# A change to a kernel

A Trainium2 kernel in raw Bass. Each change is traced through the code before it is run; then its result is given, and at the end why.

## The inputs

From the reference program:

~~~python
D_MODEL = 1024
BATCH = 1
SEQ = 512
DEPTH = 1
N_HEADS = 8
QK_NOPE_DIM = 64
QK_ROPE_DIM = 32
V_HEAD_DIM = 64
Q_LORA_RANK = 256
KV_LORA_RANK = 128
ATTN_WIDTH = N_HEADS * V_HEAD_DIM
CONV_WIDTH = 512
CONV_K = 3
N_BRANCH = 2
BRANCH_WIDTH = 512
D_FF = 2816
N_SUB = 3
ROPE_THETA = 10000.0
Q_BLOCK = 128
EPS = 1e-6
IN_COLS = Q_LORA_RANK + KV_LORA_RANK + QK_ROPE_DIM + 3 * CONV_WIDTH + N_BRANCH * D_MODEL
GRID_W = 64
CTX_LEN = 256
D_FOURIER = 256
FOURIER_GROUPS = 4
D_CONV = 256
CONV_WIDTH_2 = 31
N_NA_HEADS = 8
NA_HEAD_DIM = 64
D_NA = N_NA_HEADS * NA_HEAD_DIM
WIN_ROWS = 8
WIN_COLS = 16
QKV_START = D_FOURIER + 2 * D_CONV
KV_START = QKV_START + D_NA
D_IN = QKV_START + 3 * D_NA
D_MIX = D_FOURIER + D_CONV + D_NA
D_FF_2 = 4 * D_MODEL
N_MOD = 6
RMS_EPS = 1e-6
LN_EPS = 1e-5
_drawn_inputs = setup_inputs
def setup_inputs(seed=0):
    out = dict(first_inputs(seed))
    for name, value in second_inputs(seed + 1).items():
        if name != "x":
            out[name + "_2"] = value
    return out
def setup_inputs(seed=0):
    import zlib
    import numpy as np
    out = dict(_drawn_inputs(seed))
    spreads = {}
    factors = {'b_ada': 2.979,
     'q_a_norm': 8.0,
     'kv_a_norm': 8.0,
     'q_norm_nope': 8.0,
     'k_norm_nope': 8.0,
     'q_norm_rope': 8.0,
     'k_norm_rope': 8.0,
     'norm1_g_2': 4.511,
     'conv_dw_b_2': 30.781,
     'conv_norm_g_2': 20.909,
     'conv_norm_b_2': 49.707,
     'conv_pw_b_2': 44.007,
     'na_rpb_2': 8.0,
     'norm2_g_2': 3.664}
    for name, (base, spread) in spreads.items():
        noise = np.random.default_rng([zlib.crc32(name.encode()), seed]).standard_normal(out[name].shape)
        drawn = base * np.exp(spread * noise) if base else spread * noise
        out[name] = __import__('jax').numpy.asarray(drawn.astype(out[name].dtype))
    for name, factor in factors.items():
        out[name] = (out[name] * factor).astype(out[name].dtype)
    return out
~~~

## The kernel

This version passes the check below. Parts that the changes do not touch are left out, as marked.

~~~python
import numpy as np
import concourse.bass as bass
from concourse import mybir
from contextlib import ExitStack, contextmanager
F32 = mybir.dt.float32
F32R = mybir.dt.float32r
I32 = mybir.dt.int32
ALU = mybir.AluOpType
ACT = mybir.ActivationFunctionType
AX = mybir.AxisListType
P = 128
D = 1024
KC = D // P
S = 512
TT = S // P
CTX = 256
FF = 2816
EPS, LN_EPS = 1e-6, 1e-5
H = 8
DN, DR, DV = 64, 32, 64
DQ = DN + DR
QR, KR = 256, 128
CW, CK = 512, 3
COLS, ROWS = 64, 8
WIN = 16
QC = 16
KW = 32
NEAR = (0, QC // 2, QC // 2 + WIN, 2 * WIN)
VARIANT = (0, 1, 1, 2)
RPB_R, RPB_C = 2 * ROWS - 1, 2 * WIN - 1
SPAN = (ROWS - 1) * RPB_C + KW + WIN
BIAS_BANKS = (2, 3, 5)
SPAN_IN = SPAN - SPAN % 16
CW2, CK2 = 256, 31
PAD2 = CK2 // 2
DH = 64
# ... lines 37 to 40 left out
RING = 4
LEAD = 3
STRIP = KC * P
GEM = 256
GEM_RING = 4
# ... lines 46 to 48 left out
U_FFN0 = 0
U_LATENT = U_FFN0 + FFN_STRIPS
U_CONV = U_LATENT + 4
U_GATE = U_CONV + 12
U_BRANCH = U_GATE + 16
U_OUT = U_BRANCH + KC
# ... lines 55 to 57 left out
U_OUT2 = U_IN2 + 18
U_MLP = U_OUT2 + KC
MLP_PARTS = 4
STRIPS = U_MLP + MLP_PARTS * 2 * KC
V_NORM, V_N1G, V_N2G, V_FIN = 0, 24, 32, 40
V_QA, V_KVA, V_DWB, V_LNG, V_LNB, V_PWB, V_CONV, V_ROWS = 48, 50, 51, 53, 55, 57, 59, 71
C_1, C_2, C_CTX = 0, 8, 16
M_2, M_CTX, M_COLS = 72, 120, 136
A_1, A_2, A_CTX, A_COLS = 0, 24, 40, 48
class Tally:
    def __init__(self, sem):
        self.sem, self.n, self.it, self.per, self.start = sem, 0, None, 0, 0
    def enter(self, it, per):
        self.it, self.per, self.start = it, per, self.n
    def leave(self, times):
        assert self.n == self.start + self.per, (self.sem, self.n, self.start, self.per)
        self.n, self.it = self.start + self.per * times, None
    def add(self, k=1):
        self.n += k
        return self.n if self.it is None else self.it * self.per + self.n
@contextmanager
def loop(eng, times, *tallies):
    if times == 1:
        yield 0
        return
    with eng.Fori(0, times) as it:
        for t, per in tallies:
            t.enter(it, per)
        yield it
        for t, per in tallies:
            t.leave(times)
def block_pair_kernel(nc, a, out):
    with ExitStack() as ctx:
        place = [(nc.sbuf_base + 63) // 64 * 64]
        def sb(name, shape, dt=F32, over=None):
            size = int(np.prod(shape[1:])) * 4
            offset = place[0] if over is None else over
            if over is None:
                place[0] += (size + 63) // 64 * 64
            t = nc.alloc_sbuf_tensor_at(name, shape, dt, offset=offset)
            where[name] = offset
            return t
        where = {}
        X = sb("X", [P, KC * S])
        H_HI = sb("H_HI", [P, KC * S], F32R)
        H_LO = sb("H_LO", [P, KC * S], F32R)
        place[0] += 64
        COL3 = sb("COL3", [P, 2 * CK2])
        CSIL = sb("CSIL", [P, 3 * KC])
        RMS = sb("RMS", [P, 2 * TT])
        A_HI = sb("A_HI", [P, KC * S], F32R)
        A_LO = sb("A_LO", [P, KC * S], F32R)
        RAW = sb("RAW", [P, RING * STRIP])
# ... lines 111 to 117 stand in the diff
        FLIP = sb("FLIP", [P, P])
        SUM32 = sb("SUM32", [P, 32])
        MOD = sb("MOD", [P, M_COLS])
        AMOD = sb("AMOD", [P, A_COLS])
        GHALF = sb("GHALF", [P, 3 * KC])
        CONST = sb("CONST", [P, 4])
        STAT = sb("STAT", [P, 256])
        FOLDED = sb("FOLDED", [P, M_COLS * 4])
        SQ = sb("SQ", [P, 2 * S])
        UN = sb("UN", [P, 2 * S])
        NRM = sb("NRM", [P, 4 * S], over=where["SQ"])
# ... lines 129 to 131 left out
        HF = sb("HF", [P, 2 * S], over=where["UN"])
        SSUM = sb("SSUM", [P, S])
# ... lines 134 to 137 left out
        GBUF = sb("GBUF", [P, GEM_RING * KC * GEM], over=scratch)
        GACC = sb("GACC", [P, 2 * GEM], over=scratch + GEM_RING * KC * GEM * 4)
        PBUF = sb("PBUF", [P, 3 * KC * GEM], over=scratch + 35 * 1024)
        GTURN = sb("GTURN", [P, GEM], over=where["GACC"] + 2 * GEM * 4)
        GATES = sb("GATES", [P, 2 * KC * S], over=scratch)
        XV = sb("XV", [P, 4 * S], over=scratch)
# ... lines 144 to 150 left out
        def small_sb(name, shape, dt=F32):
# ... lines 152 to 156 left out
        FREQ = small_sb("FREQ", [P, DR // 2])
# ... lines 158 to 177 left out
        KEYS = S + CTX
# ... lines 179 to 182 left out
        VTC = sb("VTC", [P, 4 * CTX], over=scratch + 52 * 1024)
# ... lines 184 to 190 left out
        ACC = sb("ACC", [P, 2 * S], over=where["A_HI"] + 6 * S * 4)
# ... lines 192 to 197 left out
        BIAS = sb("BIAS", [P, 3 * H * ROWS * KW], over=where["H_HI"])
# ... lines 199 to 204 left out
        PROB2 = sb("PROB2", [P, 4 * S], over=where["SQ"])
        XTOK = sb("XTOK", [P, TT * D], over=where["A_HI"])
# ... lines 207 to 213 stand in the diff
        def sem(name):
            return ctx.enter_context(nc.semaphore(name))
        raw_in = [sem(f"raw_in{i}") for i in range(RING)]
        hi_ready = sem("hi_ready")
        lo_ready = sem("lo_ready")
# ... lines 219 to 229 stand in the diff
        cols_turned = sem("cols_turned")
        cols_ready = sem("cols_ready")
# ... lines 232 to 238 stand in the diff
        stat_ready = sem("stat_ready")
        std_ready = sem("std_ready")
        diag_ready = sem("diag_ready")
        rinv_ready = sem("rinv_ready")
        un_ready = sem("un_ready")
        nhi_ready = sem("nhi_ready")
        h_ready = sem("h_ready")
        silu_ready = sem("silu_ready")
        ahi_ready = sem("ahi_ready")
        alo_ready = sem("alo_ready")
        dve_seq = sem("dve_seq")
        pool_seq = sem("pool_seq")
# ... lines 251 to 320 left out
        def chunk(t, k, n=S):
            return t[:, bass.ds(k * n, n)]
# ... lines 323 to 335 left out
        def window_bank(n):
            b = bank[4 + n % 4][:, :]
# ... lines 338 to 343 stand in the diff
        w2 = [rows_of(a["ffn_w2"][0, f]) for f in range(2)]
        w_in, w_out = rows_of(a["w_in"][0]), rows_of(a["w_out"][0])
        w_branch = rows_of(a["w_branch"][0].rearrange("g k d -> (g k) d"))
        w_ada, ada_2 = rows_of(a["w_ada"][0]), rows_of(a["ada_w_2"][0])
# ... lines 348 to 362 left out
        T_ADA = 9 * D // GEM
        T_2 = T_ADA + 6 * D // GEM
# ... lines 365 to 370 stand in the diff
                dst = strip_of(RAW, slot)[:, 0:src.shape[1] * src.shape[2]]
                sp.wait_ge(lo_ready, u + 1)
                sp.dma_start(dst.rearrange("p (k n) -> p k n", k=src.shape[1]), src).then_inc(raw_in[slot], 16)
            def load_gem(slot, src):
                dst = GBUF[:, slot * KC * GEM:(slot + 1) * KC * GEM].rearrange("p (k n) -> p k n", k=KC)
                sp.dma_start(dst, src).then_inc(gem_in[slot], 16)
# ... lines 377 to 380 left out
            def load_gem_after(slot, seq, src):
                sp.wait_ge(gem_done, seq - (GEM_RING - 1))
                load_gem(slot, src)
            def load_ffn(u, f, seq, w13, w2, src):
                for part, (c0, chunks) in enumerate(FFN_PARTS):
                    ups, tile_up, downs, tile_down = GEM_PLAN[f][part]
                    per = up_turn(ups, chunks)
                    def turn(it, first=0):
                        for j in range(2 * per):
                            col = (it * per + (j // 2 + c0)) * P + (j % 2) * FF
                            if j >= first:
                                load_strip(it * 2 * per + (u + j), (u + j) % RING, w13[:, :, bass.ds(col, P)])
# ... lines 393 to 399 stand in the diff
                        with loop(sp, chunks // per) as it:
                            turn(it)
                    u, seq = u + 2 * chunks, seq + ups
                    for m in range(KC):
                        load_strip(u + m, (u + m) % RING, w2[:, c0:c0 + chunks, m * P:(m + 1) * P])
                        if downs and m in GEM_AFTER:
# ... lines 406 to 443 stand in the diff
            sp.dma_start(FREQ[:, :], a["rope_freq"]).then_inc(head_in, 16)
            sp.dma_start(CAUSAL[:, :], a["causal"]).then_inc(head_in, 16)
            flat = a["na_rpb_2"].rearrange("a h r c -> (a h r c)")
# ... lines 447 to 497 left out
            sp.wait_ge(out_done, 16 * TT)
        @block.gpsimd
        def _(pool):
            pool.memset(IDENT[:, :], 0.0).then_inc(pool_seq, 1)
            pool.memset(ONES[:, :], 1.0).then_inc(const_ready, 1)
# ... lines 503 to 539 stand in the diff
            def wait_strip(u):
                pe.wait_ge(lo_ready, u + (1 + RING))
                pe.wait_ge(bank_free, u + 1)
# ... lines 543 to 559 left out
            def strips(u0, count, hi, lo, chunks=KC, n=S, each=None):
                with loop(pe, count // RING) as it:
                    for j in range(RING):
                        strip(it * RING + (u0 + j), (u0 + j) % RING, hi, lo, chunks, n, each=each if j == 0 else None)
            def first_strips(u0, hi, lo, each):
# ... lines 565 to 567 left out
                for k in range(KC):
# ... lines 569 to 573 left out
                    pe.wait_ge(each[2], each[3] + k + 1)
                    for s, cut in zip(slots, at):
# ... lines 576 to 581 stand in the diff
                strips(u0 + RING, count - RING, hi, lo)
            sq, sq_last, diag = Tally(sq_used), Tally(sq_ready), Tally(diag_ready)
            h, nhi, alo = Tally(h_ready), Tally(nhi_ready), Tally(alo_ready)
            h.n = alo.n = 2
            pe.sem_inc(strip_done, RING)
            def keep_warm(count, b=7):
                for _ in range(count):
                    pe.matmul(bank[b][:, 0:P], IDENT[:, :], ONES[:, :], start=True, stop=True)
            def stat(b=4, warm=4):
                pe.wait_ge(sq_used, sq.add(KC - 1))
                for t in range(TT):
                    pe.matmul(bank[b][:, t:t + 1], SSUM[:, t * P:(t + 1) * P], ONES[:, 0:1], start=t == 0, stop=False)
                keep_warm(warm)
                pe.wait_ge(sq_ready, sq_last.add(KC))
                for t in range(TT):
                    mm = pe.matmul(bank[b][:, t:t + 1], SQ[:, S + t * P:S + (t + 1) * P], ONES[:, 0:1], start=False, stop=t == TT - 1)
                mm.then_inc(stat_ready, 1)
# ... lines 599 to 605 left out
            def fold(c0, c1, tiles):
                pe.wait_ge(gem_done, tiles)
                for r in range(4):
                    mm = pe.matmul(bank[5][32 * r:32 * r + 32, c0:c1], SUM32[:, :],
                                   FOLDED[:, 4 * c0 + r:4 * c1:4], start=True, stop=True)
                mm.then_inc(mod_summed, 1)
            def normed():
                return nhi_ready, nhi.add(KC) - KC, h_ready, h.add(KC) - KC
            def widened(chunks):
# ... lines 615 to 621 stand in the diff
                    u += 2 * chunks
                    after_up[i]()
# ... lines 624 to 865 left out
            def turn_back(half):
                for t in range(TT):
                    if t == TT - 1 and half:
                        pe.wait_ge(std_ready, 6)
                    for k in range(4 * half, 4 * half + 4):
                        if t == 0:
                            pe.wait_ge(y_ready, k + 1)
                        mm = pe.transpose(bank[4 - 4 * half + t][:, k % 4 * P:(k % 4 + 1) * P],
                                          YT[:, k * S + t * P:k * S + (t + 1) * P], IDENT[:, :])
# ... lines 875 to 911 stand in the diff
            stat()
            spread()
# ... lines 914 to 920 left out
        def _(act):
# ... lines 922 to 925 left out
            def split_next(u0, it, j):
                u = u0 + j + LEAD
                if not isinstance(it, int) or it * RING + u < STRIPS:
                    split_hi(it * RING + u, u % RING, it + u // RING)
            silu, ahi, un = Tally(silu_ready), Tally(ahi_ready), Tally(un_ready)
            std, nhi, hsum = Tally(stat_ready), Tally(nhi_ready), Tally(head_sum)
            def square(k, j):
                act.activation(SQ[:, j * S:(j + 1) * S], chunk(X, k), ACT.Square).then_inc(sq_ready, 1)
            def token_rms(b=4):
                act.wait_ge(stat_ready, std.add())
                act.activation(RMS[:, 0:TT], bank[b][:, 0:TT], ACT.Sqrt, bias=CONST[:, 0:1], scale=1.0 / D).then_inc(std_ready, 1)
            def norm(shift, between=None):
                for k in range(KC):
                    act.wait_ge(un_ready, un.add())
                    act.activation(chunk(H_HI, k), chunk(NRM, k % 4), ACT.Identity,
                                   bias=MOD[:, shift + k:shift + k + 1]).then_inc(nhi_ready, 1)
# ... lines 942 to 964 stand in the diff
                    for j in range(RING):
                        split_next(u0, it, j)
# ... lines 967 to 988 left out
            def mixer1():
# ... lines 990 to 1037 left out
                def values():
                    for n in range(2 * H, 2 * H + TT, 2):
                        act.wait_ge(turned, n + 1)
                        act.activation(chunk(V, n - 2 * H), bank[4 + n % 4][:, :], ACT.Copy).then_inc(turn_act, 1)
                attend(0, lambda p: (p % TT + 1) * P, PROB, PT,
                       lambda c, src: act.activation(chunk(A_HI, c), src, ACT.Copy), values)
                with loop(act, KC // RING) as it:
                    for j in range(RING):
# ... lines 1046 to 1052 stand in the diff
                    split_next(U_CTX, 0, s)
                    act.wait_ge(strip_done, U_CTX + s + 1 + RING)
                    dst = KT2[:, s * KEYS + S:(s + 1) * KEYS] if s < 4 else chunk(VTC, s - 4, CTX)
                    act.activation(dst, bank[(U_CTX + s) % RING][:, 0:CTX], ACT.Copy).then_inc(bank_free, 1)
# ... lines 1057 to 1107 left out
                def outputs():
                    for i, m in enumerate((2, 3, 0, 1)):
# ... lines 1110 to 1112 left out
                        else:
                            ins = act.activation(chunk(A_HI, m), bank[4 + i][:, :], ACT.Identity,
                                                 bias=COL1[:, V_PWB + m - 2:V_PWB + m - 1])
# ... lines 1116 to 1122 stand in the diff
                for part in range(MLP_PARTS):
                    u = U_MLP + 2 * KC * part
                    with loop(act, KC // RING) as it:
                        for j in range(RING):
                            split_next(u, it, j)
                            act.wait_ge(strip_done, it * RING + (u + j + 1 + RING))
                            act.activation(SG[:, j % 2 * S:(j % 2 + 1) * S], bank[(u + j) % RING][:, :],
                                           ACT.Relu).then_inc(silu_ready, 1)
# ... lines 1131 to 1163 stand in the diff
            norm(48)
            u = U_FFN1
            for i, (_, chunks) in enumerate(FFN_PARTS):
                ffn_up(u, chunks)
                u += 2 * chunks
                if i == 1:
                    act.wait_ge(ctx_in, 16)
                    for t in range(2):
                        act.activation(SQ[:, :], CTOK[:, t * D:(t + 1) * D], ACT.Square,
                                       accum_out=STAT[:, 200 + t:201 + t]).then_inc(ctx_sq, 1)
# ... lines 1174 to 1180 stand in the diff
                        act.wait_ge(ctx_full, k + 1)
                        act.activation(chunk(C_HI, k, CTX), chunk(HF, k % 4, CTX), ACT.Copy).then_inc(chi_ready, 1)
# ... lines 1183 to 1191 left out
        def _(dve):
            seq = Tally(dve_seq)
            def after(ins):
                ins.then_inc(dve_seq, 1)
                dve.wait_ge(dve_seq, seq.add())
            def split_lo(u, slot):
                dve.wait_ge(hi_ready, u + 1)
                dve.tensor_tensor(strip_of(W_LO, slot), strip_of(RAW, slot), strip_of(W_HI, slot).bitcast(F32),
                                  ALU.subtract).then_inc(lo_ready, 1)
            def split_next(u0, it, j, per=RING):
                u = u0 + j + LEAD
                if not isinstance(it, int) or it * per + u < STRIPS:
                    split_lo(it * per + u, u % RING)
            silu, ahi, nhi, std = Tally(silu_ready), Tally(ahi_ready), Tally(nhi_ready), Tally(std_ready)
            hsq, hstd, rinv = Tally(head_sq), Tally(head_std), Tally(rinv_ready)
# ... lines 1207 to 1213 stand in the diff
                for k in range(KC):
                    if k < 2:
# ... lines 1216 to 1228 left out
            def gem_step(slot, seq_no, vec, at, also=None):
                dve.wait_ge(gem_in[slot], gem_of[slot].add(16))
                if not isinstance(seq_no, int) or seq_no:
                    dve.wait_ge(gem_done, seq_no)
# ... lines 1233 to 1239 stand in the diff
                after(dve.tensor_tensor(MOD[:, c0:c1], bank[5][:, c0:c1], COL2[:, bias:bias + c1 - c0], ALU.add))
            def factors(dst, scale, weight):
                return dve.scalar_tensor_tensor(out=AMOD[:, dst:dst + KC], in0=MOD[:, scale:scale + KC], scalar=1.0,
                                                in1=COL1[:, weight:weight + KC], op0=ALU.add, op1=ALU.mult)
# ... lines 1244 to 1254 left out
                def normed(k):
                    if k >= 4:
                        dve.wait_ge(h_ready, start + k - 3)
                    dve.scalar_tensor_tensor(out=chunk(NRM, k % 4), in0=chunk(X, k), scalar=AMOD[:, factor + k:factor + k + 1],
                                             in1=bank[4][:, :], op0=ALU.mult, op1=ALU.mult).then_inc(un_ready, 1)
# ... lines 1260 to 1269 left out
                        between(k // 2)
            def ffn_up(u0, chunks, ups, seq_no, vec, tile, also):
# ... lines 1272 to 1281 stand in the diff
                        dve.wait_ge(strip_done, it * 2 * per + (g + 2 + RING))
                        dve.tensor_tensor(HF[:, p * S:(p + 1) * S], SG[:, p * S:(p + 1) * S], bank[(g + 1) % RING][:, :],
                                          ALU.mult).then_inc(bank_free, 2)
                        split_next(u0, it, 2 * c + 1, 2 * per)
                        dve.wait_ge(ahi_ready, ahi.add())
                        dve.tensor_tensor(chunk(A_LO, it * per + c), HF[:, p * S:(p + 1) * S],
# ... lines 1288 to 1293 stand in the diff
                        split_next(u0, it, j)
                        dve.wait_ge(strip_done, it * RING + (u0 + j + 1 + RING))
# ... lines 1296 to 1610 left out
            def context():
# ... lines 1612 to 1614 left out
                for k in range(KC + 1):
# ... lines 1616 to 1622 left out
                    if k >= 1:
                        dve.wait_ge(chi_ready, k)
                        dve.tensor_tensor(chunk(C_LO, k - 1, CTX), chunk(HF, (k - 1) % 4, CTX),
                                          chunk(C_HI, k - 1, CTX).bitcast(F32), ALU.subtract).then_inc(clo_ready, 1)
# ... lines 1627 to 1643 stand in the diff
            norm(A_1 + 2 * KC, 48)
            ffn(U_FFN1, 1, T_ADA, C_2, 2 * KC, C_CTX, [last_gate, context_rms, second_modulation], [nothing, context, nothing])
# ... lines 1646 to 1662 left out
    turn = 2 * np.pi * np.outer(feat, feat) / DH
    two = np.kron(np.eye(2), np.cos(turn)), np.kron(np.eye(2), np.sin(turn))
    tok = np.arange(S)
    turn = 2 * np.pi * (np.outer(tok, tok) % S) / S
    scale = 1.0 / np.sqrt(S * DH)
# ... lines 1668 to 1693 left out
~~~

## The check

Each version is built for the chip and then run in the instruction-level simulator with its race detector on. The run must end, and the outputs must be finite and agree with the reference within bounds. A version can fail by a data race, a semaphore race, a deadlock, NaN or inf, wrong values, a read of memory that it has not written, or a refusal by the build. The simulator fills memory that was never written with NaN and refuses most reads of bytes that still belong to an earlier tile.

## Change 1, to the kernel above

~~~diff
--- before.py
+++ after.py
@@ -111,7 +111,6 @@
         W_HI = sb("W_HI", [P, RING * STRIP], F32R)
         W_LO = sb("W_LO", [P, RING * STRIP], F32R)
         COL1 = sb("COL1", [P, V_ROWS + 1])
-        CRAW = sb("CRAW", [P, 3 * KC])
         COL2 = sb("COL2", [P, M_CTX])
         IDENT = sb("IDENT", [P, P])
         ONES = sb("ONES", [P, P])
@@ -207,7 +206,10 @@
         ROWS1 = sb("ROWS1", [V_ROWS, P], over=where["A_LO"])
         ROWS2 = sb("ROWS2", [M_CTX, P], over=where["A_LO"] + 512)
         ROWS3 = sb("ROWS3", [2 * CK2, P], over=where["A_LO"] + 1024)
-        GROW = sb("GROW", [1, 3 * GEM], over=where["A_LO"] + 2048)
+        CROW = sb("CROW", [3 * KC, P], over=where["A_LO"] + 1536)
+        GROW = sb("GROW", [P, 2 * GEM], over=where["A_LO"] + 2048)
+        CWIDE = sb("CWIDE", [P, KC * 32], over=where["A_LO"] + 4096)
+        PBUF3 = sb("PBUF3", [P, KC * GEM], over=where["A_LO"] + 8192)
         YT = sb("YT", [P, KC * S], over=where["H_HI"])
         YTOK = sb("YTOK", [P, TT * D], over=where["A_HI"])
         bank = [ctx.enter_context(nc.psum_tensor(f"bank{i}", [P, S], F32)) for i in range(8)]
@@ -219,11 +221,16 @@
         strip_done = sem("strip_done")
         bank_free = sem("bank_free")
         rows_in = sem("rows_in")
-        x_in = sem("x_in")
+        x_in = [sem(f"x_in{i}") for i in range(TT)]
         gem_in = [sem(f"gem_in{i}") for i in range(GEM_RING)]
         gem_done = sem("gem_done")
-        pe_gem_in = [sem(f"pe_gem_in{i}") for i in range(3)]
-        pe_gem_done = sem("pe_gem_done")
+        pe_gem_in = [sem(f"pe_gem_in{i}") for i in range(4)]
+        cwide_zero = sem("cwide_zero")
+        cond_turned = sem("cond_turned")
+        xsq_done = sem("xsq_done")
+        first_raw = [sem(f"first_raw{i}") for i in range(RING)]
+        first_hi = sem("first_hi")
+        first_lo = sem("first_lo")
         grow_ready = sem("grow_ready")
         ident_ready = sem("ident_ready")
         const_ready = sem("const_ready")
@@ -232,7 +239,8 @@
         cond_in = sem("cond_in")
         cond_ready = sem("cond_ready")
         x_turned = sem("x_turned")
-        x_ready = sem("x_ready")
+        x_act = sem("x_act")
+        x_dve = sem("x_dve")
         mod_summed = sem("mod_summed")
         sq_ready = sem("sq_ready")
         sq_used = sem("sq_used")
@@ -338,6 +346,19 @@
             return b if n >= 8 else b.rearrange("p (t f) -> p t f", t=4)
         def strip_of(t, slot):
             return t[:, slot * STRIP:(slot + 1) * STRIP]
+        X_ORDER = (6, 7, 4, 5, 0, 1, 2, 3)
+        X_ACT = (0, 4, 6)
+        def first_tile(k):
+            if k < GEM_RING:
+                return GBUF[:, k * KC * GEM:(k + 1) * KC * GEM]
+            if k < GEM_RING + 3:
+                return PBUF[:, (k - GEM_RING) * KC * GEM:(k - GEM_RING + 1) * KC * GEM]
+            return PBUF3[:, :]
+        first_in = gem_in + pe_gem_in
+        def first_half(t, slot, half):
+            return t[:, slot * STRIP + half * STRIP // 2:slot * STRIP + (half + 1) * STRIP // 2]
+        def shift_and_scale(t, k):
+            return t[:, 0:2 * KC].rearrange("p (s k) -> p s k", s=2)[:, :, k:k + 1]
         def rows_of(w):
             return w.rearrange("(k p) n -> p k n", p=P)
         w13 = [rows_of(a["ffn_w13"][0, f]) for f in range(2)]
@@ -365,6 +386,14 @@
         rpb = nc.dram_tensor("rpb_padded", (2 * WIN + H * RPB_R * RPB_C,), F32, kind="Internal").ap()
         IN2_COLS = [c * P for c in (0, 1, 4, 2, 5, 3)] + [c * P for c in range(6, 18)]
         block = ctx.enter_context(nc.Block())
+        def rows(eng, done, dst, names):
+            at = 0
+            for name in names:
+                v = a[name]
+                flat = v.rearrange(" ".join("abc"[:len(v.shape)]) + " -> (" + " ".join("abc"[:len(v.shape)]) + ")") if len(v.shape) > 1 else v
+                n = int(np.prod(v.shape)) // P
+                eng.dma_start(dst[at:at + n, :], flat.rearrange("(r p) -> r p", p=P)).then_inc(done, 16)
+                at += n
         @block.sync
         def _(sp):
             def load_strip(u, slot, src):
@@ -393,7 +422,7 @@
                             if ups and j % 2 and j // 2 < GEM_RING:
                                 load_gem_after(j // 2, it * GEM_RING + (seq + j // 2), src(tile_up(it, j // 2)))
                     if u == U_FFN0:
-                        turn(0, LEAD)
+                        turn(0, RING)
                         for it in range(1, chunks // per):
                             turn(it)
                     else:
@@ -406,38 +435,28 @@
                             g = GEM_AFTER.index(m)
                             load_gem_after(g, seq + g, src(tile_down(0, g)))
                     u, seq = u + KC, seq + downs
-            def rows(dst, names):
-                at = 0
-                for name in names:
-                    v = a[name]
-                    flat = v.rearrange(" ".join("abc"[:len(v.shape)]) + " -> (" + " ".join("abc"[:len(v.shape)]) + ")") if len(v.shape) > 1 else v
-                    n = int(np.prod(v.shape)) // P
-                    sp.dma_start(dst[at:at + n, :], flat.rearrange("(r p) -> r p", p=P)).then_inc(rows_in, 16)
-                    at += n
             def ada(t):
                 return w_ada[:, :, bass.ds(t * GEM, GEM)]
             def ada2(t):
                 return ada_2[:, :, bass.ds((t - T_ADA) * GEM, GEM)]
-            with nc.allow_non_contiguous_dma(reason="1024 numbers, 8 to a partition"):
-                for i, name in enumerate(("c", "c_2", "c_ctx_2")):
-                    v = a[name] if len(a[name].shape) > 1 else a[name].unsqueeze(0)
-                    sp.dma_start(CRAW[:, i * KC:(i + 1) * KC], v.rearrange("a (k p) -> p (a k)", p=P)).then_inc(cond_in, 16)
-            for t in range(GEM_RING):
-                load_gem(t, ada(t))
-                if t == 1:
-                    rows(ROWS1, ["norm_w", "norm1_g_2", "norm2_g_2", "final_norm_g_2", "q_a_norm", "kv_a_norm", "conv_dw_b_2",
-                                 "conv_norm_g_2", "conv_norm_b_2", "conv_pw_b_2", "conv_w"])
-                    rows(ROWS2, ["b_ada", "ada_b_2"])
-                    rows(ROWS3, ["conv_dw_w_2"])
-                    for i in range(TT):
-                        sp.dma_start(XTOK[:, i * D:(i + 1) * D], a["x"][0, i * P:(i + 1) * P, :]).then_inc(x_in, 16)
-                else:
-                    i = (0, None, 1, 2)[t]
-                    sp.dma_start(PBUF[:, i * KC * GEM:(i + 1) * KC * GEM].rearrange("p (k n) -> p k n", k=KC),
-                                 ada(5 + i)).then_inc(pe_gem_in[i], 16)
-            load_gem_after(0, GEM_RING, ada(GEM_RING))
-            for j in range(LEAD):
-                load_strip(U_FFN0 + j, j, w13[0][:, :, j // 2 * P + j % 2 * FF:j // 2 * P + j % 2 * FF + P])
+            def load_chunk(k):
+                tile = first_tile(k).rearrange("p (k s n) -> p k s n", k=KC, s=2)
+                for i in range(2):
+                    sp.dma_start(tile[:, :, i, :], w_ada[:, :, i * D + k * P:i * D + (k + 1) * P]).then_inc(first_in[k], 16)
+            def load_halves(half):
+                for j in range(RING):
+                    src = w13[0][:, half * KC // 2:(half + 1) * KC // 2, j // 2 * P + j % 2 * FF:j // 2 * P + j % 2 * FF + P]
+                    sp.dma_start(first_half(RAW, j, half).rearrange("p (k n) -> p k n", k=KC // 2),
+                                 src).then_inc((first_raw, raw_in)[half][j], 16)
+            for i in range(TT):
+                sp.dma_start(XTOK[:, i * D:(i + 1) * D], a["x"][0, i * P:(i + 1) * P, :]).then_inc(x_in[i], 16)
+            load_chunk(0)
+            load_halves(0)
+            for k in range(1, 4):
+                load_chunk(k)
+            load_halves(1)
+            for k in range(4, KC):
+                load_chunk(k)
             load_ffn(U_FFN0, 0, 8, w13[0], w2[0], ada)
             with nc.allow_non_contiguous_dma(reason="512 positions, one to a partition"):
                 sp.dma_start(POS[:, :], a["positions"].rearrange("a (t p) -> p (a t)", p=P)).then_inc(head_in, 16)
@@ -503,37 +522,35 @@
             pool.memset(CONST[:, 0:1], EPS).then_inc(const_ready, 1)
             pool.memset(CONST[:, 1:2], LN_EPS).then_inc(const_ready, 1)
             pool.memset(RPB[:, H * SPAN_IN:], 0.0)
-            pool.memset(SSUM[:, :], 0.0).then_inc(pool_seq, 1)
+            pool.memset(CWIDE[:, :], 0.0).then_inc(cwide_zero, 1)
             pool.wait_ge(pool_seq, 1)
             pool.affine_select(out=IDENT[:, :], in_=IDENT[:, :], compare_op=ALU.not_equal, fill=1.0, base=0,
                                pattern=[[-1, P]], channel_multiplier=1).then_inc(ident_ready, 1)
             pool.wait_ge(ident_ready, 1)
             pool.tensor_tensor(SUM32[:, :], IDENT[:, 0:32], IDENT[:, 32:64], ALU.add).then_inc(pool_seq, 1)
             for i in (2, 3):
-                pool.wait_ge(pool_seq, i + 1)
+                pool.wait_ge(pool_seq, i)
                 pool.tensor_tensor(SUM32[:, :], SUM32[:, :], IDENT[:, 32 * i:32 * i + 32], ALU.add).then_inc(pool_seq, 1)
-            pool.wait_ge(pool_seq, 5)
+            pool.wait_ge(pool_seq, 4)
             pool.sem_inc(const_ready, 1)
             pool.memset(FLIP[:, :], 0.0).then_inc(pool_seq, 1)
-            pool.wait_ge(pool_seq, 6)
+            pool.wait_ge(pool_seq, 5)
             pool.affine_select(out=FLIP[:, :], in_=FLIP[:, :], compare_op=ALU.not_equal, fill=1.0, base=1 - P,
                                pattern=[[1, P]], channel_multiplier=1).then_inc(flip_ready, 1)
             sq, seq = Tally(sq_ready), Tally(pool_seq)
-            seq.n = 6
+            seq.n = 5
             def sum_squares(clear):
                 if clear:
                     pool.wait_ge(stat_ready, clear)
-                    pool.memset(SSUM[:, :], 0.0).then_inc(pool_seq, 1)
-                    seq.add()
-                pool.wait_ge(pool_seq, seq.n)
+                pool.memset(SSUM[:, :], 0.0).then_inc(pool_seq, 1)
+                pool.wait_ge(pool_seq, seq.add())
                 for k in range(KC - 1):
                     pool.wait_ge(sq_ready, sq.add())
                     pool.tensor_tensor(SSUM[:, :], SSUM[:, :], SQ[:, k % 2 * S:(k % 2 + 1) * S], ALU.add).then_inc(pool_seq, 1)
                     pool.wait_ge(pool_seq, seq.add())
                     pool.sem_inc(sq_used, 1)
                 sq.add()
-            sum_squares(0)
-            for norms in range(1, 6):
+            for norms in range(5):
                 sum_squares(norms)
         @block.tensor
         def _(pe):
@@ -576,6 +593,29 @@
                         mm = pe.matmul(bank[s][:, :], W_HI[:, cut], chunk(lo, k), start=False, stop=k == KC - 1)
                         if k == KC - 1:
                             mm.then_inc(strip_done, 1)
+            def begin(u0, hi, lo, each):
+                for k in range(KC):
+                    if k + 1 < KC:
+                        modulate(k + 1)
+                    if k == 0:
+                        pe.wait_ge(first_hi, RING)
+                    if k == KC // 2:
+                        pe.wait_ge(lo_ready, u0 + RING + RING)
+                    pe.wait_ge(each[0], each[1] + k + 1)
+                    at = [slice(s * STRIP + k * P, s * STRIP + (k + 1) * P) for s in range(RING)]
+                    for s, cut in enumerate(at):
+                        pe.matmul(bank[s][:, :], W_HI[:, cut], chunk(hi, k), start=k == 0, stop=False)
+                    if k + 1 < KC:
+                        turn_modulation(k + 1)
+                    if k == 0:
+                        pe.wait_ge(first_lo, RING)
+                    for s, cut in enumerate(at):
+                        pe.matmul(bank[s][:, :], W_LO[:, cut], chunk(hi, k), start=False, stop=False)
+                    pe.wait_ge(each[2], each[3] + k + 1)
+                    for s, cut in enumerate(at):
+                        mm = pe.matmul(bank[s][:, :], W_HI[:, cut], chunk(lo, k), start=False, stop=k == KC - 1)
+                        if k == KC - 1:
+                            mm.then_inc(strip_done, 1)
             def new_strips(u0, count, hi, lo, each):
                 first_strips(u0, hi, lo, each)
                 strip(u0 + LEAD, (u0 + LEAD) % RING, hi, lo)
@@ -615,7 +655,10 @@
                 return alo_ready, alo.add(chunks) - chunks
             def ffn(u, after_up, after_down):
                 for i, (_, chunks) in enumerate(FFN_PARTS):
-                    if i == 0:
+                    if u == U_FFN0:
+                        begin(u, H_HI, H_LO, normed())
+                        strips(u + RING, 2 * chunks - RING, H_HI, H_LO)
+                    elif i == 0:
                         new_strips(u, 2 * chunks, H_HI, H_LO, normed())
                     else:
                         strips(u, 2 * chunks, H_HI, H_LO)
@@ -875,37 +918,44 @@
                     mm.then_inc(y_turned, 1)
             def nothing():
                 pass
-            def modulate(i):
-                pe.wait_ge(pe_gem_in[i], 16)
-                for k in range(KC):
-                    mm = pe.matmul(bank[(6, 7, 5)[i]][0:1, 0:GEM], CSIL[:, C_1 + k:C_1 + k + 1],
-                                   PBUF[:, (i * KC + k) * GEM:(i * KC + k + 1) * GEM], start=k == 0, stop=k == KC - 1)
-                mm.then_inc(pe_gem_done, 1)
+            def modulate(k):
+                pe.wait_ge(first_in[k], 32)
+                tile = first_tile(k)
+                for i in range(KC):
+                    g = i % 4
+                    mm = pe.matmul(bank[6 + k % 2][32 * g:32 * g + 32, 0:GEM], CWIDE[:, 32 * i:32 * i + 32],
+                                   tile[:, i * GEM:(i + 1) * GEM], start=i < 4, stop=i >= 4)
+                mm.then_inc(gem_done, 1)
+            def turn_modulation(k):
+                pe.wait_ge(grow_ready, k + 1)
+                for i in range(2):
+                    at = k % 2 * GEM + i * P
+                    mm = pe.matmul(bank[5][:, i * KC + k:i * KC + k + 1], GROW[:, at:at + P], ONES[:, 0:1], start=True, stop=True)
+                mm.then_inc(mod_summed, 1)
             pe.wait_ge(ident_ready, 1)
-            pe.wait_ge(cond_ready, 1)
+            pe.wait_ge(cond_in, 16 * 3)
+            pe.transpose(bank[3][:, 0:3 * KC], CROW[:, :], IDENT[0:3 * KC, 0:3 * KC]).then_inc(cond_turned, 1)
+            for t in range(TT):
+                pe.wait_ge(x_in[t], 16)
+                for k in X_ORDER:
+                    if t == 0 and k == 3:
+                        pe.wait_ge(cond_ready, 2)
+                    mm = pe.transpose(bank[k][:, t * P:(t + 1) * P], XTOK[:, t * D + k * P:t * D + (k + 1) * P], IDENT[:, :])
+                    if t == TT - 1:
+                        mm.then_inc(x_turned, 1)
+            pe.wait_ge(const_ready, 4)
+            pe.wait_ge(rows_in, 16 * 14)
+            pe.wait_ge(x_dve, 3)
+            for at, rows, n in ((16, ROWS1, V_ROWS), (128, ROWS2, M_CTX), (256, ROWS3, 2 * CK2)):
+                pe.transpose(bank[5][:, at:at + n], rows[:, :], IDENT[0:n, 0:n]).then_inc(cols_turned, 1)
+            pe.wait_ge(x_act, 1)
             modulate(0)
-            pe.wait_ge(x_in, 16 * TT)
-            for k in range(KC):
-                if k >= RING:
-                    pe.wait_ge(x_ready, k - RING + 1)
-                for t in range(TT):
-                    mm = pe.transpose(bank[k % RING][:, t * P:(t + 1) * P], XTOK[:, t * D + k * P:t * D + (k + 1) * P],
-                                      IDENT[:, :])
-                mm.then_inc(x_turned, 1)
-            modulate(1)
-            pe.wait_ge(const_ready, 4)
-            stat(warm=0)
-            pe.wait_ge(x_ready, KC)
-            pe.wait_ge(rows_in, 16 * 14)
-            for b, rows, dst in ((0, ROWS1, V_ROWS), (1, ROWS2, M_CTX), (2, ROWS3, 2 * CK2)):
-                pe.transpose(bank[b][:, 0:dst], rows[:, :], IDENT[0:dst, 0:dst]).then_inc(cols_turned, 1)
-            modulate(2)
             spread(warm=0)
-            pe.wait_ge(grow_ready, 3)
-            for c in range(3 * GEM // P):
-                pe.matmul(bank[5][:, 10 + c:11 + c], GROW[0:1, c * P:(c + 1) * P], ONES[0:1, 0:1], start=True, stop=True)
-            fold(0, 10, 5)
-            keep_warm(8)
+            keep_warm(4)
+            turn_modulation(0)
+            pe.wait_ge(x_act, len(X_ACT))
+            pe.wait_ge(x_dve, KC - len(X_ACT))
+            keep_warm(4)
             ffn(U_FFN0, [lambda: fold(16, 24, 12),
                          nothing, lambda: fold(24, 64, 32)], [nothing] * 3)
             mixer1()
@@ -942,23 +992,32 @@
                     if between is not None and k % 2:
                         between(k // 2)
             def ffn_up(u0, chunks):
-                with loop(act, chunks // 2) as it:
+                def turn(it, u0, c0, split=0):
                     for p in range(2):
-                        split_next(u0, it, 2 * p)
-                        split_next(u0, it, 2 * p + 1)
+                        for j in (2 * p, 2 * p + 1):
+                            if j >= split:
+                                split_next(u0, it, j)
                         g = u0 + 2 * p
                         act.wait_ge(strip_done, it * RING + (g + 1 + RING))
                         act.activation(SG[:, p * S:(p + 1) * S], bank[g % RING][:, :], ACT.Silu).then_inc(silu_ready, 1)
                         act.wait_ge(bank_free, it * RING + (g + 2 + RING))
-                        act.activation(chunk(A_HI, it * 2 + p), HF[:, p * S:(p + 1) * S], ACT.Copy).then_inc(ahi_ready, 1)
-            def down(u0, squares):
-                if squares:
+                        act.activation(chunk(A_HI, it * 2 + (c0 + p)), HF[:, p * S:(p + 1) * S], ACT.Copy).then_inc(ahi_ready, 1)
+                if u0 == U_FFN0:
+                    turn(0, u0, 0, split=1)
+                    with loop(act, chunks // 2 - 1) as it:
+                        turn(it, u0 + RING, 2)
+                else:
+                    with loop(act, chunks // 2) as it:
+                        turn(it, u0, 0)
+            def down(u0, squares=None):
+                if squares is not None:
                     for k in range(KC + 1):
                         if k < KC:
                             split_next(u0, 0, k)
                         if k:
                             act.wait_ge(bank_free, u0 + k + RING)
-                            act.wait_ge(sq_used, squares + k - 2)
+                            if squares + k > 2:
+                                act.wait_ge(sq_used, squares + k - 2)
                             square(k - 1, (k - 1) % 2)
                     return
                 with loop(act, KC // RING) as it:
@@ -1046,7 +1105,7 @@
                         split_next(U_BRANCH, it, j)
                         act.wait_ge(merged, it * RING + (j + 1))
                         act.activation(chunk(H_HI, it * RING + j), UN[:, j % 2 * S:(j % 2 + 1) * S], ACT.Copy).then_inc(mhi_ready, 1)
-                down(U_OUT, 2 * (KC - 1))
+                down(U_OUT, KC - 1)
             def mixer2():
                 act.wait_ge(gem_done, T_2)
                 def context_strip(s):
@@ -1116,7 +1175,7 @@
                         ins.then_inc(mix_hi, 1)
                 attend(1, lambda p: S, PROB2, PT2,
                        lambda c, src: act.activation(by_rows(chunk(A_HI, 4 + c)), by_tiles(src), ACT.Copy), outputs)
-                down(U_OUT2, 4 * (KC - 1))
+                down(U_OUT2, 3 * (KC - 1))
             def mlp():
                 token_rms()
                 norm(M_2 + 3 * KC)
@@ -1131,33 +1190,54 @@
                             act.wait_ge(bank_free, it * RING + (u + j + 1 + RING))
                             act.activation(chunk(A_HI, it * RING + j), HF[:, j % 2 * S:(j % 2 + 1) * S],
                                            ACT.Copy).then_inc(ahi_ready, 1)
-                    down(u + KC, 5 * (KC - 1) if part == MLP_PARTS - 1 else 0)
-            act.wait_ge(cond_in, 16 * 3)
-            act.activation(CSIL[:, :], CRAW[:, :], ACT.Silu).then_inc(cond_ready, 1)
+                    down(u + KC, 4 * (KC - 1) if part == MLP_PARTS - 1 else None)
+            rows(act, cond_in, CROW, ["c", "c_2", "c_ctx_2"])
+            rows(act, rows_in, ROWS2, ["b_ada", "ada_b_2"])
+            rows(act, rows_in, ROWS1, ["norm_w", "norm1_g_2", "norm2_g_2", "final_norm_g_2", "q_a_norm", "kv_a_norm", "conv_dw_b_2",
+                                       "conv_norm_g_2", "conv_norm_b_2", "conv_pw_b_2", "conv_w"])
+            rows(act, rows_in, ROWS3, ["conv_dw_w_2"])
+            act.wait_ge(cond_turned, 1)
+            act.wait_ge(cwide_zero, 1)
+            act.activation(CSIL[:, :], bank[3][:, 0:3 * KC], ACT.Silu).then_inc(cond_ready, 1)
+            act.activation(CWIDE[:, :].rearrange("p (k i) -> p k i", i=32)[:, :, 0], bank[3][:, 0:KC], ACT.Silu).then_inc(cond_ready, 1)
+            def copy_x(n):
+                act.wait_ge(x_turned, n + 1)
+                act.activation(chunk(X, X_ORDER[n]), bank[X_ORDER[n]][:, :], ACT.Copy).then_inc(x_act, 1)
+            def first_rows(k):
+                act.wait_ge(gem_done, k + 1)
+                if k >= 2:
+                    act.wait_ge(mod_summed, k - 1)
+                act.activation(GROW[:, k % 2 * GEM:(k % 2 + 1) * GEM], bank[6 + k % 2][:, 0:GEM], ACT.Copy).then_inc(grow_ready, 1)
+            def first_halves(half):
+                for j in range(RING):
+                    act.wait_ge((first_raw, raw_in)[half][j], 16)
+                    act.activation(first_half(W_HI, j, half), first_half(RAW, j, half),
+                                   ACT.Copy).then_inc((first_hi, hi_ready)[half], 1)
+            for t in range(TT):
+                act.wait_ge(x_in[t], 16)
+                act.activation(SQ[:, :], XTOK[:, t * D:(t + 1) * D], ACT.Square, accum_out=STAT[:, 208 + t:209 + t]).then_inc(xsq_done, 1)
+                act.wait_ge(xsq_done, t + 1)
+            copy_x(X_ACT[0])
+            act.activation(RMS[:, 0:TT], STAT[:, 208:208 + TT], ACT.Sqrt, bias=CONST[:, 0:1], scale=1.0 / D).then_inc(std_ready, 1)
+            for n in X_ACT[1:]:
+                copy_x(n)
+            act.sem_inc(bank_free, RING)
+            first_rows(0)
+            first_halves(0)
+            def between_chunks(k):
+                if k + 1 < KC:
+                    first_rows(k + 1)
+                if k == 1:
+                    first_halves(1)
             for k in range(KC):
-                act.wait_ge(x_turned, k + 1)
-                act.activation(chunk(X, k), bank[k % RING][:, :], ACT.Copy).then_inc(x_ready, 1)
-                act.wait_ge(x_ready, k + 1)
-                if k >= 2:
-                    act.wait_ge(sq_used, k - 1)
-                square(k, k % 2)
-            token_rms()
-            for i, (dst, b) in enumerate(((COL1[:, 0:V_ROWS], 0), (COL2[:, :], 1), (COL3[:, :], 2))):
-                act.wait_ge(cols_turned, i + 1)
-                act.activation(dst, bank[b][:, 0:dst.shape[1]], ACT.Copy).then_inc(cols_ready, 1)
-            act.sem_inc(bank_free, RING)
-            for u in range(LEAD):
-                act.wait_ge(raw_in[u], 16)
-                act.activation(strip_of(W_HI, u), strip_of(RAW, u), ACT.Copy).then_inc(hi_ready, 1)
-            for i in range(3):
-                act.wait_ge(pe_gem_done, i + 1)
-                act.activation(GROW[:, i * GEM:(i + 1) * GEM], bank[(6, 7, 5)[i]][0:1, 0:GEM], ACT.Copy).then_inc(grow_ready, 1)
-            norm(0)
+                act.wait_ge(un_ready, un.add())
+                act.activation(chunk(H_HI, k), chunk(NRM, k % 4), ACT.Identity, bias=MOD[:, k:k + 1]).then_inc(nhi_ready, 1)
+                between_chunks(k)
             u = U_FFN0
             for i, (_, chunks) in enumerate(FFN_PARTS):
                 ffn_up(u, chunks)
                 u += 2 * chunks
-                down(u, KC - 1 if i == 2 else 0)
+                down(u, 0 if i == 2 else None)
                 u += KC
             mixer1()
             token_rms()
@@ -1174,7 +1254,7 @@
                         act.wait_ge(ctx_sq, t + 1)
                     act.activation(STAT[:, 200:202], STAT[:, 200:202], ACT.Sqrt, bias=CONST[:, 0:1],
                                    scale=1.0 / D).then_inc(ctx_std, 1)
-                down(u, 3 * (KC - 1) if i == 2 else 0)
+                down(u, 2 * (KC - 1) if i == 2 else None)
                 u += KC
                 if i == 1:
                     for k in range(KC):
@@ -1207,7 +1287,12 @@
             gem_seq = KC + 2
             h_own, alo_own = Tally(h_ready), Tally(alo_ready)
             h_own.n = alo_own.n = 2
+            for _ in range(KC):
+                nhi.add()
+                h_own.add()
             gem_of = [Tally(gem_in[i]) for i in range(GEM_RING)]
+            for t in gem_of:
+                t.add(32)
             def gem_tile(slot, vec, at):
                 g = GBUF[:, slot * KC * GEM:(slot + 1) * KC * GEM]
                 acc = GACC[:, 0:GEM], GACC[:, GEM:]
@@ -1233,7 +1318,7 @@
                 if also is not None:
                     after(gem_tile(slot, also, at + (T_2 - T_ADA)))
                 gem_tile(slot, vec, at).then_inc(gem_done, 1)
-            summed = [0]
+            summed = [KC]
             def mod_columns(c0, c1, bias):
                 summed[0] += 1
                 dve.wait_ge(mod_summed, summed[0])
@@ -1272,10 +1357,11 @@
                 gem, per = [], up_turn(ups, chunks)
                 if ups:
                     gem = [(t, 16) for t in gem_of] + [(seq, 4 * gem_seq + (2 * (gem_seq + 1) if also is not None else 0))]
-                with loop(dve, chunks // per, (silu, per), (ahi, per), (alo_own, per), *gem) as it:
+                def turn(it, skip=False):
                     for c in range(per):
                         p, g = c % 2, u0 + 2 * c
-                        split_next(u0, it, 2 * c, 2 * per)
+                        if c or not skip:
+                            split_next(u0, it, 2 * c, 2 * per)
                         dve.wait_ge(alo_ready, alo_own.add(0) - 1)
                         alo_own.add()
                         dve.wait_ge(silu_ready, silu.add())
@@ -1288,6 +1374,13 @@
                                           chunk(A_HI, it * per + c).bitcast(F32), ALU.subtract).then_inc(alo_ready, 1)
                         if ups and c < GEM_RING:
                             gem_step(c, it * GEM_RING + (seq_no + c), vec, tile(it, c), also if c % 2 else None)
+                if u0 == U_FFN0:
+                    turn(0, skip=True)
+                    for it in range(1, chunks // per):
+                        turn(it)
+                else:
+                    with loop(dve, chunks // per, (silu, per), (ahi, per), (alo_own, per), *gem) as it:
+                        turn(it)
             def down(u0, gate, gate0, seq_no=0, vec=None, tile=None, gem_at=()):
                 def turn(it, strips):
                     for j in strips:
@@ -1627,17 +1720,44 @@
             dve.sem_inc(lo_ready, RING)
             dve.sem_inc(h_ready, 2)
             dve.sem_inc(alo_ready, 2)
-            dve.wait_ge(cond_ready, 1)
-            for t in range(5):
-                gem_step(t % GEM_RING, t, C_1, t)
+            def copy_x(n):
+                dve.wait_ge(x_turned, n + 1)
+                dve.tensor_copy(chunk(X, X_ORDER[n]), bank[X_ORDER[n]][:, :]).then_inc(x_dve, 1)
+            for n in (1, 2, 3):
+                copy_x(n)
             token_factors()
-            for u in range(LEAD):
-                split_lo(u, u)
-            dve.wait_ge(cols_ready, 2)
-            mod_columns(0, 16, 0)
-            after(factors(A_1, KC, V_NORM))
-            dve.sem_inc(gem_done, 3)
-            norm(A_1, 0)
+            for n in (5, 7):
+                copy_x(n)
+            for i, (dst, at) in enumerate(((COL1[:, 0:V_ROWS], 16), (COL2[:, :], 128), (COL3[:, :], 256))):
+                dve.wait_ge(cols_turned, i + 1)
+                ins = dve.tensor_copy(dst, bank[5][:, at:at + dst.shape[1]])
+            ins.then_inc(cols_ready, 1)
+            dve.wait_ge(cols_ready, 1)
+            dve.wait_ge(x_act, len(X_ACT))
+            dve.wait_ge(x_dve, KC - len(X_ACT))
+            def first_halves(half):
+                for j in range(RING):
+                    dve.wait_ge((first_hi, hi_ready)[half], j + 1)
+                    dve.tensor_tensor(first_half(W_LO, j, half), first_half(RAW, j, half), first_half(W_HI, j, half).bitcast(F32),
+                                      ALU.subtract).then_inc((first_lo, lo_ready)[half], 1)
+            for k in range(KC):
+                dve.wait_ge(mod_summed, k + 1)
+                after(dve.tensor_tensor(shift_and_scale(MOD, k), shift_and_scale(bank[5], k), shift_and_scale(COL2, k), ALU.add))
+                after(dve.scalar_tensor_tensor(out=AMOD[:, A_1 + k:A_1 + k + 1], in0=MOD[:, KC + k:KC + k + 1], scalar=1.0,
+                                               in1=COL1[:, V_NORM + k:V_NORM + k + 1], op0=ALU.add, op1=ALU.mult))
+                if k == 0:
+                    dve.wait_ge(rinv_ready, rinv.add())
+                if k >= 4:
+                    dve.wait_ge(h_ready, 2 + k - 3)
+                dve.scalar_tensor_tensor(out=chunk(NRM, k % 4), in0=chunk(X, k), scalar=AMOD[:, A_1 + k:A_1 + k + 1],
+                                         in1=bank[4][:, :], op0=ALU.mult, op1=ALU.mult).then_inc(un_ready, 1)
+                if k == 0:
+                    first_halves(0)
+                dve.wait_ge(nhi_ready, k + 1)
+                dve.scalar_tensor_tensor(out=chunk(H_LO, k), in0=chunk(NRM, k % 4), scalar=MOD[:, k:k + 1],
+                                         in1=chunk(H_HI, k).bitcast(F32), op0=ALU.add, op1=ALU.subtract).then_inc(h_ready, 1)
+                if k == 1:
+                    first_halves(1)
             ffn(U_FFN0, 0, 8, C_1, 0, None, [first_gate, nothing, mixer_modulation], [nothing] * 3)
             mixer1()
             token_factors()
~~~

### Trace

1. Hunks in order.
- CRAW goes. CROW, GROW [P,512], CWIDE and PBUF3 are placed over A_LO. x_in and the first-strip semaphores split; x_ready becomes x_act and x_dve.
- Helpers X_ORDER, first_tile and first_half appear, and `rows` moves to kernel scope.
- SP: loads x, eight ada chunks and half strips; `turn(0, RING)`.
- Pool: the SSUM memset moves into sum_squares, with five norms.
- PE: begin, modulate and turn_modulation (banks 5, 6, 7). x goes through all 8 banks and the column vectors through bank 5.
- ACT: row DMAs, squares of XTOK, x copies, GROW copies, halves, and a `down` with squares from 0.
- DVE: x copies, column copies from bank 5, per-chunk modulation, and a peeled first ffn_up.

2. Space in A_LO (16384 bytes). ROWS end at 1536, CROW spans 1536..2048, GROW 2048..4096, CWIDE 4096..5120 and PBUF3 8192..16384. Nothing overlaps. A_LO proper is written by DVE only after the strip_done that `begin` raises at k=7, behind every modulate and turn_modulation on PE. SBUF use shrinks.

3. Pool counts. IDENT gives pool_seq 1, SUM32 gives 2, then 3 and 4, FLIP 5. The waits are 1, 2, 3, 4, 5 and `seq.n = 5`. sum_squares(0) memsets SSUM to 6 and waits 6. sum_squares(1) waits stat_ready 1, which the stat after FFN0 gives. The squares offsets become 0, 7, 14, 21, 28 and match five norms. At offset 0, k=3 waits sq_used 1, which frees SQ half 0. Consistent.

4. Does ACT read CONST too early in the RMS step? ACT waited `cwide_zero` 1, and the CWIDE memset stands behind both CONST memsets on Pool. Each Q7 core works its own partitions in order, so completion of the later memset on all cores covers the earlier ones. STAT 208..211 are covered by `xsq_done` waits.

5. Modulation arithmetic. Chunk k holds columns k*128 and 1024+k*128, so k=0..7 cover 0..2047. For i=0..7, g=i%4, and start holds for i<4, each in its own 32-partition quadrant. The Trainium skill's PSUM page says first_mm clears the bank only on the quadrants written, so the four open groups do not disturb each other. Rows 1..31 of each quadrant get zero because CWIDE is zero there. GROW times ONES sums 128 partitions into bank 5 columns k and 8+k. Values come out right.

6. Waits in `begin`. At k=0, modulate(1) gives gem_done 2. nhi_ready 1 comes from ACT after un_ready 1, which DVE gives after mod_summed 1. turn_modulation(1) needs grow_ready 2 from between_chunks(0), which needs gem_done 2. At k=1 modulate(2) gives gem_done 3 for first_rows(2), which also waits mod_summed 1. At k=4 PE wants lo_ready 8: 4 initial plus 4 from first_halves(1) at k=1. At k=7 no further chunk is asked for. No cycle.

7. Strips. Slots 0..3 are filled by halves. SP's strip 4 waits lo_ready 5, when strip 0's second half is split. ACT skips j=0 and DVE skips c=0, both meaning u=3, so the next split is u=4. The tallies of DVE's python turns advance normally. gem_in[slot] stands at 32, so `t.add(32)` makes the next wait 48. SP's slot 0 reload waits gem_done 5, past modulate(0). h_ready starts at 2 and PE waits 3..10. These agree.

8. Banks 0..3 and 6, 7. Bank 3 is first read by ACT for CSIL and CWIDE, and PE waits cond_ready 2 before x chunk 3. `x_act` 1 frees bank 6 and `x_dve` 3 frees banks 7, 4 and 5. Later waits x_act 3 and x_dve 5 free the rest before `begin`. modulate(k+2) reuses a bank behind turn_modulation(k+1), whose grow_ready covers ACT's read. Ordered.

9. Bank 5 in the chunk loop. DVE reads it for k after mod_summed k+1. PE next writes it in turn_modulation(k+1), after grow_ready k+2. ACT raises that after un_ready k+1, which follows DVE's `after(...)` on that read. Closed.

10. Bank 5 in the column vectors. PE issues three transposes, `pe.transpose(bank[5][:, at:at + n], ...).then_inc(cols_turned, 1)`, at columns 16, 128 and 256, with no wait between them. DVE does `dve.wait_ge(cols_turned, i + 1)` and then reads `bank[5][:, at:at + ...]`. With i=0 cols_turned 1 suffices, so DVE may read columns 16..87 while PE writes 128..247. Does some other wait order them? DVE's earlier waits are std_ready and x_turned up to 8, all met before or regardless of the transposes. PE is held before them by const_ready, rows_in and `x_dve` 3; if rows_in arrives late, DVE is already parked at cols_turned. Nothing orders the pair. The old code used banks 0, 1 and 2 here.

11. Bank 5 again: turn_modulation(0). Its waits are diag_ready in spread and grow_ready 1. DVE gives the diagonal in token_factors, before the two x copies and before the column copies. grow_ready 1 is ACT's, after gem_done 1, with no tie to DVE's column reads. `cols_ready` is waited on only by DVE in the printed lines. The following `x_dve` 5 comes after the write, and even it precedes the column reads. So PE may write columns 0 and 8 of bank 5 while DVE reads columns 16..317, on all partitions. The bytes are disjoint, yet the Trainium skill's PSUM page says a TensorE write and a VectorE read in one bank and quadrant at once collide even at disjoint columns.

12. Remaining places. Row DMAs count 2+11+1=14 on rows_in and 3 on cond_in. RMS uses std_ready once, so later counts hold. Readers of cols_ready in omitted lines cannot be judged.

13. Weighing. Numbers, space and waits agree elsewhere. Two unordered PE/DVE pairs remain on bank 5, that of step 10 met first. They are byte-disjoint and partly a matter of timing, so a check by bytes alone would let them through. The forecast is a PSUM bank conflict.

Verdict before the run: it fails with a data race (chance of passing: 42 in 100).

### Result

The version failed with a data race.

~~~text
PsumBankConflict: PSUM bank conflict (core 0): DVE READ(bank5) and the earlier PE WRITE(bank5) both use PSUM bank 5, partitions 0-31, and nothing orders them: the earlier instruction is PE instruction #35 and engine DVE is only synchronized with PE instructions through #34.
Prior Instruction I-1794 :  PE Matmult out=[dt.float32@bank5_set+128:[[512, 128], [1, 120]]] in=[dt.float32@IDENT_62_set:[[128, 120], [1, 120]], dt.float32@ROWS2_136_set:[[128, 120], [1, 128]]] start_tensor_calc=True stop_tensor_calc=True is_transpose=True tile_size=(128, 128) tile_position=(0, 0)  update:S[cols_turned]++1
Current Instruction I-10039 : DVE TensorCopy wait:S[cols_turned]>=1 out=[dt.float32@COL1_60_set:[[72, 128], [1, 71]]] in=[dt.float32@bank5_set+16:[[512, 128], [1, 71]]] 
~~~

## Trying a fix

Step 10 found the reported pair: I-10039 reads `bank5` columns 16..86 with `cols_turned` at 1, while I-1794 writes 120 columns from 128. Step 11 found the sibling at `turn_modulation(0)`. DVE must wait for all three transposes, and PE for `cols_ready`.

~~~diff
--- before.py
+++ after.py
@@ -953,4 +953,5 @@
             spread(warm=0)
             keep_warm(4)
+            pe.wait_ge(cols_ready, 1)
             turn_modulation(0)
             pe.wait_ge(x_act, len(X_ACT))
@@ -1730,5 +1731,5 @@
                 copy_x(n)
             for i, (dst, at) in enumerate(((COL1[:, 0:V_ROWS], 16), (COL2[:, :], 128), (COL3[:, :], 256))):
-                dve.wait_ge(cols_turned, i + 1)
+                dve.wait_ge(cols_turned, 3)
                 ins = dve.tensor_copy(dst, bank[5][:, at:at + dst.shape[1]])
             ins.then_inc(cols_ready, 1)
~~~

Count 3 puts every column transpose before DVE's first read, and `cols_ready` 1 puts the last of those reads before PE writes bank 5 again. No cycle arises: DVE needs only x transposes, the diagonal's inputs and column transposes, all issued earlier on PE. Later bank 5 writes are chained through `un_ready` and `grow_ready`. The remaining risk is a fault hidden behind this early stop, such as a left-out wait on the old counts of `cols_ready`. Chance of passing: 70 in 100.

The patched version passed the check.

The run confirms both waits together in the simulator; the patched version was not run on a chip. It cures the fault: both waits order accesses to bank 5 that may not overlap. No run tested the `cols_ready` wait alone. In the forecast, "all issued earlier on PE" is false of the diagonal's inputs: ACT computes `RMS`. The `un_ready` and `grow_ready` chain covers the chunk loop; the later `fold` writes wait on `gem_done`. The doubt about `cols_ready` concerned left-out lines.

## Why change 1 failed

By the Trainium skill's PSUM page, a TensorE write and a VectorE read in one bank and 32-partition quadrant must be ordered, even at disjoint columns. Before the change the column transposes went to banks 0, 1 and 2, so a wait per tile was enough. On a chip, accesses that overlap would raise `PSUM_COLLISION`, status 1004, and mostly give the reader wrong data.

The trace in hindsight. Step 10 decided it. Its column range is off by one: `V_ROWS` is 71, so the first read covers columns 16..86, not 16..87, which changes nothing in the argument. Step 11 named a second pair at `turn_modulation(0)`. The failing run stopped earlier and did not show it, but the printed waits leave it open. The patched version closes it, because PE waits for `cols_ready`, which DVE raises with its third copy. Step 11's place for the diagonal, in `token_factors`, rests on left-out lines, as does the part of step 10 that names `std_ready`. The patched version's result supports the counts of steps 3, 6, 7 and 12 in the simulator only.

To carry over. When a change gathers results that had separate PSUM banks into one bank, check that accesses by different engines in the same bank and 32-partition quadrant are ordered, reads against reads and writes against writes included: each reader after the last write before it, and the next write after the last read, even where the columns are disjoint. The order may come through a chain of other waits, and accesses in different quadrants of the bank may overlap.
